# A change to a kernel

A Trainium2 kernel in Tile. Each change is traced through the code before it is run; then its result is given, and at the end why.

## The inputs

From the reference program:

~~~python
D_MODEL = 1024
BATCH = 1
SEQ = 1024
DEPTH = 2
GRID_W = 64
CTX_LEN = 256
HEAD_DIM = 64
ROPE_THETA = 10000.0
EPS = 1e-6
ATTN_SCALE = HEAD_DIM ** -0.5
Q_BLOCK = 128
ATT_WIDTH = D_MODEL // 2
ATT_HEADS = ATT_WIDTH // HEAD_DIM
ATT_KV_HEADS = ATT_HEADS // 4
ATT_GROUP = ATT_HEADS // ATT_KV_HEADS
ATT_KV_WIDTH = ATT_KV_HEADS * HEAD_DIM
POOL_WINDOWS = (2, 4, 8, 16)
POOL_WIDTH = D_MODEL // 4
POOL_GROUP_DIM = POOL_WIDTH // len(POOL_WINDOWS)
NA_WIDTH = D_MODEL // 4
NA_HEADS = NA_WIDTH // HEAD_DIM
NA_KH_MAX = 8
NA_KW = 16
MIX_WIDTH = ATT_WIDTH + POOL_WIDTH + NA_WIDTH
IN_SPLITS = (ATT_WIDTH, ATT_KV_WIDTH, ATT_KV_WIDTH, ATT_WIDTH,
             POOL_WIDTH, POOL_WIDTH,
             NA_WIDTH, NA_WIDTH, NA_WIDTH, NA_WIDTH)
IN_OFFSETS = tuple(int(o) for o in np.cumsum((0,) + IN_SPLITS))
IN_WIDTH = IN_OFFSETS[-1]
SPLIT_POINTS = IN_OFFSETS[1:-1]
kernel_name = "hybrid_parallel_heads_diffusion_block"
_drawn_inputs = setup_inputs
def setup_inputs(seed: int = 0) -> dict:
    key = jax.random.key(seed)
    ks = jax.random.split(key, 16)
    f32 = jnp.float32
    n = lambda k, shape: jax.random.normal(k, shape, f32)
    return {
        "x": n(ks[0], (BATCH, SEQ, D_MODEL)),
        "c": n(ks[1], (BATCH, D_MODEL)),
        "ctx": n(ks[2], (BATCH, CTX_LEN, D_MODEL)),
        "c_ctx": n(ks[3], (D_MODEL,)),
        "norm_gain": 1.0 + 0.02 * n(ks[4], (DEPTH, D_MODEL)),
        "w_mod": 0.5 * D_MODEL ** -0.5 * n(ks[5], (DEPTH, D_MODEL, 3 * D_MODEL)),
        "b_mod": 0.02 * n(ks[6], (DEPTH, 3 * D_MODEL)),
        "w_in": D_MODEL ** -0.5 * n(ks[7], (DEPTH, D_MODEL, IN_WIDTH)),
        "att_q_gain": 1.0 + 0.02 * n(ks[8], (DEPTH, HEAD_DIM)),
        "att_k_gain": 1.0 + 0.02 * n(ks[9], (DEPTH, HEAD_DIM)),
        "pool_w": POOL_GROUP_DIM ** -0.5 * n(ks[10], (DEPTH, len(POOL_WINDOWS), POOL_GROUP_DIM, POOL_GROUP_DIM)),
        "pool_scale": 1.0 + 0.02 * n(ks[11], (DEPTH, POOL_WIDTH)),
        "na_q_gain": 1.0 + 0.02 * n(ks[12], (DEPTH, HEAD_DIM)),
        "na_k_gain": 1.0 + 0.02 * n(ks[13], (DEPTH, HEAD_DIM)),
        "na_rpb": 0.1 * n(ks[14], (DEPTH, NA_HEADS, 2 * NA_KH_MAX - 1, 2 * NA_KW - 1)),
        "w_out": MIX_WIDTH ** -0.5 * n(ks[15], (DEPTH, MIX_WIDTH, D_MODEL)),
    }
def setup_inputs(seed=0):
    import zlib
    import numpy as np
    out = dict(_drawn_inputs(seed))
    spreads = {}
    factors = {'ctx': 5.203,
     'norm_gain': 8.0,
     'b_mod': 4.77,
     'att_q_gain': 8.0,
     'att_k_gain': 8.0,
     'pool_scale': 8.0,
     'na_q_gain': 8.0,
     'na_k_gain': 8.0,
     'na_rpb': 28.187}
    for name, (base, spread) in spreads.items():
        noise = np.random.default_rng([zlib.crc32(name.encode()), seed]).standard_normal(out[name].shape)
        drawn = base * np.exp(spread * noise) if base else spread * noise
        out[name] = __import__('jax').numpy.asarray(drawn.astype(out[name].dtype))
    for name, factor in factors.items():
        out[name] = (out[name] * factor).astype(out[name].dtype)
    return out
~~~

## The kernel

This version passes the check below. Parts that the changes do not touch are left out, as marked.

~~~python
from contextlib import ExitStack
import concourse.bass as bass
import concourse.tile as tile
from concourse import mybir
from concourse._compat import with_exitstack
F32 = mybir.dt.float32
F32R = mybir.dt.float32r
BF16 = mybir.dt.bfloat16
AF = mybir.ActivationFunctionType
ALU = mybir.AluOpType
AX = mybir.AxisListType
PSUM = bass.MemoryType.PSUM
DRAM = bass.MemoryType.DRAM
P = 128
D = 1024
SEQ = 1024
CTX = 256
NT = SEQ + CTX
DEPTH = 2
KT = D // P
NTL = SEQ // P
NTT = NT // P
HD = 64
EPS = 1e-6
NEG = -1e30
PB = 7
QB = 7
GA_SHIFTS = [[(), (0, 1), (2, 3), ()], [(4, 5), (6, 7), (8, 9), ()], [(10, 11), (12, 13), (14, 15), ()], [(16, 17), (18, 19), (), ()], [(), (), (), ()]]
C_AQ, C_AK, C_AG, C_BZ, C_NQ, C_NV, C_NG = 0, 512, 768, 1280, 1792, 2304, 2560
POOL_W = (2, 4, 8, 16)
RPB_PAD = 64
RPB_H = 15 * 31
RPB_S = 2 * RPB_PAD + DEPTH * 4 * RPB_H
def na_keys(j):
    if j < 2:
        return 0, 4, 6 - 2 * j
    if j < 6:
        return j - 2, 5, None
    return 4, 4, 14 - 2 * j
class _Env:
    pass
class _Lag:
    def __init__(self):
        self.q = []
    def later(self, k, fn):
        self.q.append((k, fn))
    def tick(self):
        due = [fn for k, fn in self.q if k <= 0]
        self.q = [(k - 1, fn) for k, fn in self.q if k > 0]
        for fn in due:
            fn()
    def flush(self):
        while self.q:
            self.tick()
@with_exitstack
# ... lines 56 to 62 left out
):
    nc = tc.nc
    PE, ACT, DVE, POOL, SP = nc.tensor, nc.scalar, nc.vector, nc.gpsimd, nc.sync
    def pool(name, bufs=1, space=None, side=None):
        kw = {}
        if space is not None:
            kw["space"] = space
        if space is not DRAM:
            kw["reuse_waits"] = "tile"
        if side is not None:
            kw["side"] = side
        return tc.tile_pool(name=name, bufs=bufs, **kw)
# ... lines 75 to 77 left out
    const = ctx.enter_context(pool("const"))
    small = ctx.enter_context(pool("small", 4))
    pss = ctx.enter_context(pool("pss", 1, PSUM))
    ps_b = [pss.tile([P, 512], F32, name=f"ps_b{i}") for i in range(3)]
    ps_c = pss.tile([P, 512], F32, name="ps_c")
# ... lines 83 to 85 left out
    def use_banks(kind):
        wide.px.close()
        wp_ = wide.px.enter_context(pool(f"psw{wide.b}_{wide.n}", 1, PSUM))
        n, w = (4, 512) if kind == "one" else (2, 1024)
        wide.t = [wp_.tile([P, w], F32, name=f"ps_w{i}") for i in range(n)]
    def ps_wide(name):
        wide.n += 1
        return wide.t[wide.n % len(wide.t)]
    ps_pair = ps_bank = ps_wide
    def ps_one(name):
        wide.b += 1
        return ps_b[wide.b % 3]
    def ps_acc(name):
        return ps_c
    def dt_(shape, name, dt=F32):
        return dram.tile(shape, dt, name=name)
    modd = [dt_([2, 3 * D], f"modd{l}") for l in range(DEPTH)]
    rpbd = dt_([64, RPB_S], "rpbd")
    xs = dt_([NTT, P, D], "xs")
    qad = dt_([4, 2, P, NT], "qad")
    kad = dt_([1, 2, P, NT], "kad")
    qnd = dt_([2, 2, P, NT], "qnd")
    knd = dt_([2, 2, P, NT], "knd")
    agd = dt_([4, P, SEQ], "agd")
    agc = dt_([2, P, 512], "agc")
    ngd = dt_([NTT, P, 256], "ngd")
    upd = dt_([2, P, NT], "upd")
    ident = const.tile([P, P], F32, name="ident")
    SP.dma_start(out=ident, in_=k_ident)
    ones = const.tile([P, 64], F32, name="ones")
    DVE.memset(ones, 1.0)
    onec = const.tile([P, 1], F32, name="onec")
    DVE.memset(onec, 1.0)
    cmask = const.tile([P, 64], F32, name="cmask")
    SP.dma_start(out=cmask, in_=k_mask)
    edge = const.tile([P, 2, 16], F32, name="edge")
    gcol = const.tile([P, 4, DEPTH], F32, name="gcol")
    def load_gains():
        for i, g in enumerate((na_k_gain, att_k_gain, att_q_gain, na_q_gain)):
            for hf in range(2):
                SP.dma_start(out=gcol[hf * 64:(hf + 1) * 64, i, :], in_=g.rearrange("l d -> d l"))
        DVE.tensor_scalar(out=gcol[:, 2:4], in0=gcol[:, 2:4], scalar1=0.125, scalar2=None, op0=ALU.mult)
    hh = const.tile([P, KT, NT], F32R, name="hh")
    hl = const.tile([P, KT, NT], F32R, name="hl")
    cvec = const.tile([P, KT, 2], F32, name="cvec")
    acol = const.tile([P, DEPTH, 2, KT], F32, name="acol")
    bcol = const.tile([P, DEPTH, 2, KT], F32, name="bcol")
    nbcol = const.tile([P, DEPTH, 2, KT], F32, name="nbcol")
    def rsqrt(v, n, tag):
        t = small.tile([P, n], F32, tag=tag + "t", name="rs_t")
        y = small.tile([P, n], F32, tag=tag + "y", name="rs_y")
        a = small.tile([P, n], F32, tag=tag + "a", name="rs_a")
        ACT.activation(out=t, in_=v, func=AF.Ln)
        ACT.activation(out=y, in_=t, func=AF.Exp, scale=-0.5)
        DVE.tensor_tensor(out=a, in0=y, in1=y, op=ALU.mult)
        DVE.scalar_tensor_tensor(out=a, in0=a, scalar=-0.5, in1=v, op0=ALU.mult, op1=ALU.mult)
        DVE.scalar_tensor_tensor(out=y, in0=a, scalar=1.5, in1=y, op0=ALU.add, op1=ALU.mult)
        return y
    def sigmoid(dst, src):
        ACT.activation(out=dst, in_=src, func=AF.Exp, scale=-1.0)
        ACT.activation(out=dst, in_=dst, func=AF.Ln, bias=onec)
        ACT.activation(out=dst, in_=dst, func=AF.Exp, scale=-1.0)
    def mod_part(l, c0, wpool, wbufs):
        st = _Env()
        def step(k):
            if k == 0:
                st.b = wpool.tile([P, 256], F32, name="bmod")
# ... lines 153 to 156 left out
            t = wpool.tile([P, D], F32, name="wmod", bufs=wbufs)
# ... lines 158 to 161 left out
            if k == KT - 1:
                m = wpool.tile([P, 256], F32, name="msb")
# ... lines 164 to 168 left out
    def mod_cols(l):
        g = small.tile([P, KT], F32, tag="gcol", name="gcol")
        SP.dma_start(out=g, in_=norm_gain[l].rearrange("(k p) -> p k", p=P))
        for v in range(2):
            SP.dma_start(out=bcol[:, l, v, :], in_=modd[l][v, 0:D].rearrange("(k p) -> p k", p=P))
            s = small.tile([P, KT], F32, tag="scol", name="scol")
            SP.dma_start(out=s, in_=modd[l][v, D:2 * D].rearrange("(k p) -> p k", p=P))
            DVE.scalar_tensor_tensor(out=acol[:, l, v, :], in0=s, scalar=1.0, in1=g, op0=ALU.add, op1=ALU.mult)
            DVE.tensor_scalar(out=nbcol[:, l, v, :], in0=bcol[:, l, v, :], scalar1=-1.0, scalar2=None, op0=ALU.mult)
    def rows3(t):
        return t.rearrange("p (k c) -> p k c", c=P)
    def h_norm(n, hp=None):
        ss = small.tile([P, 4], F32, tag="lnss", name="lnss")
        xts, outs = [], []
        def add(xt):
            o = rows3(hp.tile([P, D], F32, name="xn", bufs=4)) if hp else hl[:, :, NTL * P:(NTL + 1) * P]
            i = len(xts)
            xts.append(xt)
            outs.append(o if hp else xt)
            ACT.activation(out=o, in_=xt, func=AF.Square, accum_out=ss[:, i:i + 1])
        def done():
            vv = small.tile([P, 4], F32, tag="lnv", name="lnv")
            DVE.tensor_scalar(out=vv[:, :n], in0=ss[:, :n], scalar1=1.0 / D, scalar2=EPS, op0=ALU.mult, op1=ALU.add)
            y = rsqrt(vv[:, :n], n, "ln")
            for i, xt in enumerate(xts):
                DVE.tensor_scalar(out=outs[i], in0=xt, scalar1=y[:, i:i + 1], scalar2=None, op0=ALU.mult)
            return outs
        return add, done
    def h_norm_all(xts):
        add, done = h_norm(len(xts))
        for xt in xts:
            add(xt)
        return done()
    def h_steps(l, t0, xns, hp, tname="htmp"):
# ... lines 203 to 205 left out
        def step(k):
            ps = ps_one("ps_ht")
            for i in range(n):
                PE.transpose(ps[:, i * P:(i + 1) * P], xns[i][:, k, :], ident)
            a, b, nb = acol[:, l, v, k:k + 1], bcol[:, l, v, k:k + 1], nbcol[:, l, v, k:k + 1]
            dst = hh[:, k, t0 * P:t0 * P + w]
            ACT.activation(out=dst, in_=ps[:, :w], func=AF.Identity, scale=a, bias=b)
            tmp = hp.tile([P, 512], F32, name=tname, bufs=2)
            POOL.tensor_scalar(out=tmp[:, :w], in0=dst.bitcast(F32), scalar1=1.0, scalar2=nb, op0=ALU.mult, op1=ALU.add)
            DVE.scalar_tensor_tensor(out=hl[:, k, t0 * P:t0 * P + w], in0=ps[:, :w], scalar=a, in1=tmp[:, :w],
                                     op0=ALU.mult, op1=ALU.subtract)
        return [lambda k=k: step(k) for k in range(KT)]
    def x_rows(t):
        return x[0, t * P:(t + 1) * P, :] if t < NTL else ctx_in[0, (t - NTL) * P:(t - NTL + 1) * P, :]
    def split_w(pair, raw, cols):
        ACT.activation(out=pair[0][:, cols], in_=raw, func=AF.Copy)
        DVE.tensor_tensor(out=pair[1][:, cols], in0=raw, in1=pair[0][:, cols].bitcast(F32), op=ALU.subtract)
    CHUNKS = ((0, 4), (4, 4), (8, 2))
# ... lines 224 to 230 left out
    def load_x(t0, n, tiles):
        for i, xt in enumerate(tiles):
            SP.dma_start(out=xt, in_=rows3(x_rows(t0 + i)))
        return tiles
    x0 = load_x(0, 4, [rows3(pm.tile([P, D], F32, name="xt", bufs=8)) for _ in range(4)])
    vrow = pm.tile([40, P], F32, name="vrow")
    for r, v in ((0, c[0]), (8, c_ctx), (16, norm_gain[0]), (24, b_mod[0, 0:2 * D])):
        v = v.rearrange("(k p) -> k p", p=P)
        SP.dma_start(out=vrow[r:r + v.shape[0]], in_=v)
    sel = pm.tile([P, 2], F32, name="sel")
    SP.dma_start(out=sel, in_=k_sel)
    def mod_load(j):
        blk = stg.tile([P, KT, 256], F32, name="wmod", bufs=4)
        for i in range(2):
            SP.dma_start(out=blk[:, :, i * P:(i + 1) * P],
                         in_=w_mod[0, :, i * D + j * P:i * D + (j + 1) * P].rearrange("(k p) c -> p k c", p=P))
        return blk
    def mod_rows(blk):
        ps = ps_acc("ps_mod")
        for k in range(KT):
            g = k % 4 * 32
            PE.matmul(ps[g:g + 32, 0:256], csel[:, k, :], blk[:, k, :], start=(k < 4), stop=(k >= 4))
        m = pm.tile([P, 256], F32, name="mrows", bufs=2)
        ACT.activation(out=m, in_=ps[:, 0:256], func=AF.Copy)
        return m
    def mod_set(j, m):
        ps = ps_one("ps_sel")
        for i in range(2):
            PE.matmul(ps[:, 2 * i:2 * i + 2], m[:, i * P:(i + 1) * P], sel, start=True, stop=True)
        DVE.tensor_scalar(out=acol[:, 0, :, j], in0=ps[:, 2:4], scalar1=vcol[:, 32 + j:33 + j], scalar2=vcol[:, 16 + j:17 + j],
                          op0=ALU.add, op1=ALU.mult)
        DVE.tensor_scalar(out=bcol[:, 0, :, j], in0=ps[:, 0:2], scalar1=vcol[:, 24 + j:25 + j], scalar2=None, op0=ALU.add)
        DVE.tensor_scalar(out=nbcol[:, 0, :, j], in0=bcol[:, 0, :, j], scalar1=-1.0, scalar2=None, op0=ALU.mult)
# ... lines 264 to 266 left out
    vcol = pm.tile([P, 40], F32, name="vcol")
    DVE.tensor_copy(vcol, ps[:, 0:40])
    DVE.tensor_scalar(out=vcol[:, 32:40], in0=vcol[:, 32:40], scalar1=1.0, scalar2=None, op0=ALU.add)
    csig = pm.tile([P, 16], F32, name="csig")
    sigmoid(csig, vcol[:, 0:16])
    for v in range(2):
        DVE.tensor_tensor(out=cvec[:, :, v], in0=vcol[:, v * KT:(v + 1) * KT], in1=csig[:, v * KT:(v + 1) * KT], op=ALU.mult)
    csel = pm.tile([P, KT, 32], F32, name="csel")
# ... lines 275 to 277 left out
    def emit_bias(kz):
        z = kz.tile([64, RPB_PAD], F32, name="rpbz")
        DVE.memset(z, 0.0)
        SP.dma_start(out=rpbd[:, 0:RPB_PAD], in_=z)
        SP.dma_start(out=rpbd[:, RPB_S - RPB_PAD:], in_=z)
        SP.dma_start(out=rpbd[:, RPB_PAD:RPB_S - RPB_PAD],
                     in_=na_rpb.rearrange("l h a b -> (l h a b)").unsqueeze(0).to_broadcast([64, DEPTH * 4 * RPB_H]))
    def head(src, h, kind, cols):
        return src[h // 2, kind, h % 2 * 64:(h % 2 + 1) * 64, cols]
    def load_parts(t, src, h, cols, top=0):
        for kind in range(2):
            i = kind ^ top
            SP.dma_start(out=t[i * 64:(i + 1) * 64].bitcast(F32), in_=head(src, h, kind, cols))
    for l in range(DEPTH):
        last = l == DEPTH - 1
# ... lines 293 to 302 left out
        def fill(n=1):
            for _ in range(n):
                if todo:
                    todo.pop(0)()
        def load_w_tile(cols, k):
            wh = wp.tile([P, 512], F32R, name="wh", bufs=9)
            wl = wp.tile([P, 512], F32R, name="wl", bufs=9)
            raw = wp.tile([P, 512], F32, name="wraw", bufs=4)
            o = 0
            for c0, w in cols:
                SP.dma_start(out=raw[:, o:o + w], in_=w_in[l, k * P:(k + 1) * P, c0:c0 + w])
                o += w
            split_w((wh, wl), raw[:, :o], slice(0, o))
            return wh, wl
        def load_w(cols):
            return [load_w_tile(cols, k) for k in range(KT)]
        def proj_tok(W, t, n, off=0):
            ps = ps_bank("ps_tok")
            ts_ = slice(t * P, (t + 1) * P)
            for k in range(KT):
                wh, wl = W[k]
                a, b = hh[:, k, ts_], hl[:, k, ts_]
                PE.matmul(ps[:, :n], a, wh[:, off:off + n], start=(k == 0), stop=False)
                PE.matmul(ps[:, :n], a, wl[:, off:off + n], start=False, stop=False)
                PE.matmul(ps[:, :n], b, wh[:, off:off + n], start=False, stop=(k == KT - 1))
            return ps
        def feat_step(ps, W, k, f, t0, n):
            wh, wl = W[k]
            fs, ts_ = slice(f * P, (f + 1) * P), slice(t0, t0 + n)
            PE.matmul(ps[:, :n], wh[:, fs], hh[:, k, ts_], start=(k == 0), stop=False)
            PE.matmul(ps[:, :n], wh[:, fs], hl[:, k, ts_], start=False, stop=False)
            PE.matmul(ps[:, :n], wl[:, fs], hh[:, k, ts_], start=False, stop=(k == KT - 1))
        def proj_feat(W, f, t0, n, bank=None):
            ps = (bank or ps_bank)("ps_feat")
            for k in range(KT):
                feat_step(ps, W, k, f, t0, n)
            return ps
        def silu_to(dst, ps, n, s=None):
            s = s or wp.tile([P, 512], F32, name="sig", bufs=2)
            sigmoid(s[:, :n], ps)
            DVE.tensor_tensor(out=dst, in0=ps, in1=s[:, :n], op=ALU.mult)
        ntok = SEQ if last else NT
        L = ntok + (24 if last else 32)
        streams = [(0, 8, SEQ)] + ([] if last else [(SEQ, 24 + SEQ, CTX)])
        def pool_mix(f):
            z = zt[:, f]
            sa = pb.tile([P, NT + 32], F32, name="sa", tag="sa")
            sb = pb.tile([P, NT + 32], F32, name="sb", tag="sb")
            pl = pb.tile([P, NT], F32, name="pl")
# ... lines 352 to 366 left out
        def pool_out(f, pl):
            wbd = pb.tile([P, P], F32, name="wbd", bufs=2)
# ... lines 369 to 371 left out
            psc = pb.tile([P, 1], F32, name="psc", bufs=2)
# ... lines 373 to 379 left out
        def pool_in(f, t0, n, ps):
            if f < 2:
                o = t0 + (8 if t0 < SEQ else 24)
                ACT.activation(out=zt[:, f, o:o + n], in_=ps[:, :n], func=AF.Copy)
            else:
                silu_to(ub[:, f - 2, t0:t0 + n], ps[:, :n], n)
        if l:
            W = early_w + [load_w_tile([(C_BZ, 512)], k) for k in range(2, KT)]
# ... lines 388 to 403 left out
        else:
            W = []
            banks = [ps_bank("ps_feat") for _ in range(4)]
            rows = None
            x1 = [rows3(pm.tile([P, D], F32, name="xt", bufs=8)) for _ in range(4)]
            for j in range(KT + 4):
# ... lines 410 to 425 left out
                if j == KT:
                    SP.dma_start(out=edge, in_=k_edge)
                    x2 = load_x(NTL, 2, [rows3(pm.tile([P, D], F32, name="xt", bufs=8)) for _ in range(2)])
# ... lines 429 to 439 left out
        if l:
            av = lp.tile([P, NTT, 128], F32, name="av")
        nv = lp.tile([P, NTT, 256], F32, name="nv")
        if not l:
            av = lp.tile([P, NTT, 128], F32, name="av")
# ... lines 445 to 447 left out
        zt = pb.tile([P, 2, NT + 32], F32, name="zt")
        ub = pb.tile([P, 2, NT], F32, name="ub")
# ... lines 450 to 482 left out
        W = load_w([(C_NG, 256)])
        if l == 0:
            load_gains()
        for t in range(ntq):
            ps = proj_tok(W, t, 256)
            g = wp.tile([P, 512], F32, name="gate", bufs=2)
# ... lines 489 to 496 left out
        W = load_w([(C_AK, 256), (C_NV, 256)])
        ipx = ExitStack()
        def open_ip():
            env.ip = ipx.enter_context(pool(f"ip{l}", side=left))
            ip = env.ip
            cs, sn = [ip.tile([P, NTL, 64], F32, name=n) for n in ("cos", "sin")]
# ... lines 503 to 505 left out
            for nm, gain in (("k", att_k_gain), ("q", att_q_gain)):
                g = ip.tile([P, 64], F32, name="g" + nm)
# ... lines 508 to 510 left out
                ct = ip.tile([P, NTL, 64], F32, name="ct" + nm)
                st = ip.tile([P, NTL, 64], F32, name="st" + nm)
# ... lines 513 to 522 left out
        def qk_norm(ps, nh, t, rope):
            ip = env.ip
            w = nh * 64
            sq = ip.tile([P, 512], F32, name="sq", bufs=2)
            ACT.activation(out=sq[:, :w], in_=ps, func=AF.Square)
            ss = small.tile([P, 8], F32, tag="qss", name="qss")
            DVE.reduce_sum(out=ss[:, :nh], in_=sq[:, :w].rearrange("p (h d) -> p h d", d=64), axis=AX.X)
            v = small.tile([P, 8], F32, tag="qv", name="qv")
            DVE.tensor_scalar(out=v[:, :nh], in0=ss[:, :nh], scalar1=1.0 / HD, scalar2=EPS, op0=ALU.mult, op1=ALU.add)
            y = rsqrt(v[:, :nh], nh, "qk")
            xn = ip.tile([P, 512], F32, name="qkn", bufs=3)
# ... lines 534 to 539 left out
            r = ip.tile([P, 512], F32, name="qkr", bufs=3)
            r2 = ip.tile([P, 512], F32, name="qkr2", bufs=1)
# ... lines 542 to 553 left out
        def qk_store(xr, np_, t, gain, dst):
# ... lines 555 to 557 left out
            hi = env.ip.tile([P, 4, P], F32R, name="qkhi", bufs=3)
            lo = env.ip.tile([P, 4, P], F32R, name="qklo", bufs=3)
# ... lines 560 to 579 left out
        W = load_w([(C_AQ, 512)])
# ... lines 581 to 587 left out
        W = load_w([(C_NQ, 512)])
# ... lines 589 to 600 left out
        W = load_w([(C_AG, 512)])
        gates = []
        def gate_tok(t):
            ps = proj_tok(W, t, 512)
            g = wp.tile([P, 512], F32, name="gate", bufs=2)
            silu_to(g, ps, 512)
            SP.dma_start(out=agc[t - NTL], in_=g)
        def gate_out(ps, f, t0, n, s=None):
            g = s or wp.tile([P, 512], F32, name="gate", bufs=2)
            silu_to(g, ps, 512, s)
            SP.dma_start(out=agd[f, :, t0:t0 + n], in_=g)
        def gate_feat(f, t0, n):
            gate_out(proj_feat(W, f, t0, n, ps_one if f == 3 else None), f, t0, n)
# ... lines 614 to 623 left out
        ak_ = akx.enter_context(pool(f"attk{l}", side=left))
        tab_bufs = [(ak_.tile([P, 14, 64], F32, name=f"ntab{i}"), ak_.tile([P, 10, 64], F32, name=f"itab{i}")) for i in range(2)]
        def kst():
            return ak_.tile([P, NT], F32R, name="kst", bufs=6)
        def load_high(src, h):
            k1 = kst()
            for i in range(2):
                SP.dma_start(out=k1[i * 64:(i + 1) * 64].bitcast(F32), in_=head(src, h, 1, slice(0, NT)))
            return k1
        def load_gk(g):
            k1, k2 = load_high(kad, g), kst()
            SP.dma_start(out=k2[64:128].bitcast(F32), in_=head(kad, g, 0, slice(0, NT)))
            POOL.memset(k2[0:64].bitcast(F32), 0.0)
            POOL.memset(k2[0:1].bitcast(F32), 1.0)
            return k1, k2
        def na_table(h):
            T, I = tab_bufs[h % 2]
            for qr in range(2):
                off = RPB_PAD + (l * 4 + h) * RPB_H + (1 - qr) * 31 + 15
                SP.dma_start(out=T[qr * 64:(qr + 1) * 64],
                             in_=bass.AP(rpbd.tensor, rpbd.offset + off, [[RPB_S - 1, 64], [31, 14], [1, 64]]))
            DVE.tensor_tensor(out=T, in0=T, in1=cmask.unsqueeze(1).to_broadcast([P, 14, 64]), op=ALU.add)
        def na_inner(h):
            T, I = tab_bufs[h % 2]
            ACT.activation(out=I, in_=T[:, 2:12], func=AF.Copy)
            POOL.memset(I[0:64, 8:10], NEG)
            POOL.memset(I[64:128, 0:1], NEG)
            POOL.memset(I[64:128, 9:10], NEG)
        def load_nq(h, c0, n):
            t = ak_.tile([P, 512], F32R, name="nq", tag="q", bufs=QB)
            load_parts(t[:, :n], qnd, h, slice(c0, c0 + n), 1 - h % 2)
            return t
        cur = {}
        def na_keys_load(pr):
            heads = (2 * pr, 2 * pr + 1)
            k1 = [load_high(knd, h) for h in heads]
            k2 = kst()
            SP.dma_start(out=k2.bitcast(F32), in_=knd[pr, 0])
            cur["k", pr] = [(k1[hi], k2[hi * 64:(hi + 1) * 64]) for hi in range(2)]
        def na_q(pr, cc):
            cur["q", pr, cc] = [load_nq(2 * pr + hi, cc * 512, 512 if cc < 2 else 256) for hi in range(2)]
# ... lines 665 to 670 left out
        def store_u(f, t0, n, u, eng=DVE):
            dst = hh[:, f, t0:t0 + n]
            ACT.activation(out=dst, in_=u, func=AF.Copy)
            eng.tensor_tensor(out=hl[:, f, t0:t0 + n], in0=u, in1=dst.bitcast(F32), op=ALU.subtract)
        def pool_u(f, t0, n):
            u = ap_.tile([P, 512], F32, name="fin", tag="fin", bufs=4)
            SP.dma_start(out=u[:, :n], in_=upd[f, :, t0:t0 + n])
            store_u(4 + f, t0, n, u[:, :n])
        def pair_unit(t, f, qs, ks, kbase, vs, k0, nk, tabs, gsrc):
# ... lines 680 to 685 left out
            def scores(hi):
                q1, q2 = qs(hi)
                k1, k2 = ks[hi]
                S = ps_pair("ps_s")
                segs = [(base, k0 * P, 512 - base), (512, k0 * P + 512 - base, 256)] if nk else []
                segs.append((768, SEQ, 256))
                for o, kc, n in segs:
                    kc -= kbase
                    PE.matmul(S[:, o:o + n], q1, k1[:, kc:kc + n], start=True, stop=False)
                    PE.matmul(S[:, o:o + n], q2, k2[:, kc:kc + n], start=False, stop=True)
                m = small.tile([P, 1], F32, tag="m2", name="m2")
                DVE.reduce_max(out=m, in_=S[:, 768:1024], axis=AX.X)
                if nk:
                    m1 = small.tile([P, 1], F32, tag="m1", name="m1")
                    DVE.tensor_tensor_reduce(out=S[:, base:768], in0=S[:, base:768], in1=tabs[hi], scale=1.0, scalar=m,
                                             op0=ALU.add, op1=ALU.max, accum_out=m1)
                    m = m1
                nm = small.tile([P, 1], F32, tag="nm", name="nm")
                DVE.tensor_scalar(out=nm, in0=m, scalar1=-1.0, scalar2=None, op0=ALU.mult)
                st.s[hi] = S, nm
            def weights(hi):
                if hi == 0:
                    st.gate = ap_.tile([P, P], F32, name="ngate", bufs=3)
                    SP.dma_start(out=st.gate, in_=gsrc)
                    st.rg = ap_.tile([P, P], F32, name="rg", bufs=3)
                S, nm = st.s[hi]
                p = ap_.tile([P, 1024], F32, name="prob", tag="prob", bufs=PB)
                sm = small.tile([P, 1], F32, tag="sm", name="sm")
                ACT.activation(out=p[:, base:1024], in_=S[:, base:1024], func=AF.Exp, bias=nm, accum_out=sm)
                r = small.tile([P, 1], F32, tag="rr", name="rr")
# ... lines 716 to 719 left out
            def transposes(hi):
                p = st.p[hi]
                blocks = [p[:, base + i * P:base + (i + 1) * P] for i in range(nt)] + ([st.rg] if hi else [])
                pt = ap_.tile([P, 1024], F32, name="probt", tag="prob", bufs=PB)
                for i0 in range(0, len(blocks), 4):
                    part = blocks[i0:i0 + 4]
                    T = ps_one("ps_t")
                    for i, b in enumerate(part):
                        PE.transpose(T[:, i * P:(i + 1) * P], b, ident)
                    o = pt[:, i0 * P:(i0 + len(part)) * P]
                    ACT.activation(out=o, in_=T[:, :len(part) * P], func=AF.Copy)
                st.pt[hi] = pt
            def values():
                o_ps = ps_acc("ps_o")
                for i, kt in enumerate(tiles):
                    for hi in range(2):
                        PE.matmul(o_ps[hi * 64:(hi + 1) * 64, 0:P], vs(hi, kt), st.pt[hi][:, i * P:(i + 1) * P],
                                  start=(i == 0), stop=(i == nt - 1))
                u = ap_.tile([P, P], F32, name="una", bufs=2)
                DVE.tensor_tensor(out=u, in0=o_ps[:, 0:P], in1=st.pt[1][:, nt * P:(nt + 1) * P], op=ALU.mult)
                store_u(f, t * P, P, u, POOL)
            return scores, weights, transposes, values
        units, before = [], {}
        for h in range(2):
            before[3 + h] = [lambda h=h: na_inner(h)]
        def early(i, fn):
            before.setdefault(max(i, 0), []).append(fn)
        order = [0, 1, 6, 7, 4, 5, 2, 3] + list(range(NTL, ntq))
        for pr in range(2):
            s0 = len(units)
            units += [("n", pr, t) for t in order]
            early(s0, lambda pr=pr: na_q(pr, 1))
            if not last:
                early(s0 + 4, lambda pr=pr: na_q(pr, 2))
            if pr == 0:
                early(s0 + 2, lambda: na_keys_load(1))
                for h in range(2):
                    early(s0 + 5 + h, lambda h=h: na_table(2 + h))
                early(len(units) - 1, lambda: na_q(1, 0))
                for h in range(2):
                    early(len(units) + 1 + h, lambda h=h: na_inner(2 + h))
            else:
                early(s0 + 4, lambda: gk(0))
        if not last:
            for g in range(2):
                for pr in range(2):
                    early(len(units) - 2, lambda f=2 * g + pr: ctx_q(f))
                    units += [("c", 2 * g + pr, t) for t in range(NTL, NTT)]
        early(len(units) - 4, lambda: gk(1))
        for i, (f, (t0, n)) in enumerate([(f, c) for f in range(2) for c in chunks]):
            early(2 + 2 * i, lambda f=f, t0=t0, n=n: pool_u(f, t0, n))
        def ctx_q(f):
            cur["cq", f] = []
            for hi in range(2):
                t2 = ap_.tile([P, 2, CTX], F32R, name="cq", tag="fin", bufs=4)
                load_parts(t2[:, 0], qad, 2 * f + hi, slice(SEQ, NT))
                POOL.memset(t2[0:64, 1].bitcast(F32), 0.0)
                SP.dma_start(out=t2[64:128, 1].bitcast(F32), in_=head(qad, 2 * f + hi, 1, slice(SEQ, NT)))
                cur["cq", f].append(t2)
        def make_unit(kind, pr, t):
            if kind == "n":
                cc = t // 4
                qt = cur["q", pr, cc]
                ts_ = slice((t - 4 * cc) * P, (t - 4 * cc + 1) * P)
                if t < NTL:
                    k0, nk, tr = na_keys(t)
                    tabs = [[b.rearrange("p a k -> p (a k)") for b in tb] for tb in tab_bufs]
                    tb = [tabs[hi][1] if tr is None else tabs[hi][0][:, tr * 64:tr * 64 + nk * P] for hi in range(2)]
                else:
                    k0, nk, tb = 0, 0, None
                return pair_unit(t, 6 + pr, lambda hi: (qt[hi][:, ts_], qt[hi][hi * 64:(hi + 1) * 64, ts_]), cur["k", pr], 0,
                                 lambda hi, kt: nv[:, kt, (2 * pr + hi) * 64:(2 * pr + hi + 1) * 64], k0, nk, tb,
                                 ngd[t, :, pr * P:(pr + 1) * P])
            f, g = pr, pr // 2
            cq = cur["cq", f]
            ts_ = slice((t - NTL) * P, (t - NTL + 1) * P)
            return pair_unit(t, f, lambda hi: (cq[hi][:, 0, ts_], cq[hi][:, 1, ts_]), [gk(g)] * 2, 0,
                             lambda hi, kt: av[:, kt, g * 64:(g + 1) * 64], 0, 0, None,
                             agc[t - NTL, :, f * P:(f + 1) * P])
        gks = {}
        def gk(g):
            if g not in gks:
                gks[g] = load_gk(g)
            return gks[g]
        def ga_unit(cc, g, pr):
            f = 2 * g + pr
            cs = slice(cc * 512, (cc + 1) * 512)
            st = _Env()
            st.q1, st.q2, st.mx = [None] * 2, [None] * 2, [None] * 2
            st.p, st.acc = {}, [None] * 2
            def shift(i):
                hi, j = divmod(i, 10)
                if j == 0:
                    for lst in (st.q1, st.q2):
                        lst[hi] = ak_.tile([P, 512], F32R, name="gq", tag="q", bufs=QB)
                        load_parts(lst[hi], qad, 2 * f + hi, cs)
                    st.mx[hi] = small.tile([P, 4, 3], F32, tag="gmx", name="gmx")
                q1, mx = st.q1[hi], st.mx[hi]
                k1 = gk(g)[0]
                S = ps_one("ps_m")
                if j < 8:
                    qt, half = divmod(j, 2)
                    PE.matmul(S, q1[:, qt * P:(qt + 1) * P], k1[:, half * 512:(half + 1) * 512], start=True, stop=True)
                    DVE.reduce_max(out=mx[:, qt, half:half + 1], in_=S, axis=AX.X)
                    return
                q0 = 2 * (j - 8)
                for i in range(2):
                    PE.matmul(S[:, i * 256:(i + 1) * 256], q1[:, (q0 + i) * P:(q0 + i + 1) * P], k1[:, SEQ:NT], start=True, stop=True)
                DVE.reduce_max(out=mx[:, q0:q0 + 2, 2], in_=S.rearrange("p (a b) -> p a b", a=2), axis=AX.X)
                if j < 9:
                    return
                nn = small.tile([P, 4], F32R, tag="gnn", name="gnn")
                DVE.tensor_reduce(out=nn, in_=mx, op=ALU.max, axis=AX.X, negate=True)
                row = dt_([1, 512], "gmrow")
                SP.dma_start(out=row.rearrange("o (i p) -> (o p) i", p=P), in_=nn.bitcast(F32))
                SP.dma_start(out=st.q2[hi][0:1, :].bitcast(F32), in_=row)
            def scores(hi, kp):
                k1, k2 = gk(g)
                S = ps_pair("ps_st").rearrange("p (a b) -> p a b", a=2)
                for i in range(2):
                    kc = slice((2 * kp + i) * P, (2 * kp + i + 1) * P)
                    PE.matmul(S[:, i, :], k1[:, kc], st.q1[hi], start=True, stop=False)
                    PE.matmul(S[:, i, :], k2[:, kc], st.q2[hi], start=False, stop=True)
                p = ap_.tile([P, 2, 512], F32, name="gp", tag="prob", bufs=PB)
                ACT.activation(out=p, in_=S, func=AF.Exp)
                st.p[hi, kp] = p
                pf = p.rearrange("p a b -> p (a b)")
                if kp == 1:
                    st.acc[hi] = ap_.tile([P, 1024], F32, name="gacc", tag="prob", bufs=PB)
                    POOL.tensor_tensor(out=st.acc[hi], in0=st.p[hi, 0].rearrange("p a b -> p (a b)"), in1=pf, op=ALU.add)
                elif kp > 1:
                    eng = DVE if kp == 4 else POOL
                    eng.tensor_tensor(out=st.acc[hi], in0=st.acc[hi], in1=pf, op=ALU.add)
                if kp == 4:
                    DVE.tensor_tensor(out=st.acc[hi][:, 0:512], in0=st.acc[hi][:, 0:512], in1=st.acc[hi][:, 512:1024], op=ALU.add)
            def values(kp, i):
                if kp == 0 and i == 0:
                    st.o = ps_acc("ps_go")
                kt = 2 * kp + i
                for hi in range(2):
                    PE.matmul(st.o[hi * 64:(hi + 1) * 64, :], av[:, kt, g * 64:(g + 1) * 64], st.p[hi, kp][:, i, :],
                              start=(kt == 0), stop=(kt == NTT - 1))
                if kt == NTT - 1:
                    st.osb = ap_.tile([P, 512], F32, name="gosb", tag="fin", bufs=4)
                    ACT.activation(out=st.osb, in_=st.o, func=AF.Copy)
            def finish():
                s_ps = ps_one("ps_gs")
                for hi in range(2):
                    PE.matmul(s_ps[hi * 64:(hi + 1) * 64, :], ones, st.acc[hi][:, 0:512], start=True, stop=True)
                gt = ap_.tile([P, 512], F32, name="ggate", tag="fin", bufs=4)
                SP.dma_start(out=gt, in_=agd[f, :, cs])
                r0 = ap_.tile([P, 512], F32, name="gr0", tag="fin", bufs=4)
                ACT.activation(out=r0, in_=s_ps, func=AF.Ln)
                ACT.activation(out=r0, in_=r0, func=AF.Exp, scale=-1.0)
                t1 = ap_.tile([P, 512], F32, name="gt1", tag="fin", bufs=4)
                DVE.tensor_tensor(out=t1, in0=s_ps, in1=r0, op=ALU.mult)
# ... lines 876 to 879 left out
            return shift, scores, values, finish
        gunits = [ga_unit(cc, g, pr) for cc in range(2) for g in range(2) for pr in range(2)]
        NS = 20
        shifts = [lambda i=i: gunits[0][0](i) for i in range(NS)]
        use_banks("pair")
        first = make_unit(*units[0])
        for hi in range(2):
            first[0](hi)
# ... lines 888 to 893 left out
        prev = [None, None]
        nun = len(units)
        for n, u in enumerate(units + [None, None]):
            for fn in before.get(n, ()):
# ... lines 898 to 900 left out
            for hi in range(2):
                if fns and n:
                    fns[0](hi)
                if p1:
# ... lines 905 to 907 left out
                if hi == 0 and shifts and n >= nun - (7 if last else 10):
                    shifts.pop(0)()
            for _ in range(2 if last and n >= nun - 1 else 1):
                if shifts and n >= nun - (7 if last else 10):
                    shifts.pop(0)()
# ... lines 913 to 917 left out
        while shifts:
            shifts.pop(0)()
        wo = [(pre.tile([P, D], F32R, name="woh0"), pre.tile([P, D], F32R, name="wol0"))]
        for i in range(2):
            raw = pre.tile([P, 512], F32, name="woraw")
            SP.dma_start(out=raw, in_=w_out[l, 0:P, i * 512:(i + 1) * 512])
            split_w(wo[0], raw, slice(i * 512, (i + 1) * 512))
        nu = len(gunits)
        for i in range(nu):
            shift, scores, values, finish = gunits[i]
            pv = gunits[i - 1] if i else None
            nx = gunits[i + 1] if i + 1 < nu else None
            for kp in range(5):
                m = GA_SHIFTS[kp] if nx else [()] * 4
                lagv = None
                if kp:
                    lagv = lambda h, kp=kp: values(kp - 1, h)
                elif pv:
                    lagv = lambda h: pv[2](4, h)
                scores(0, kp)
                for j in m[0]:
                    nx[0](j)
# ... lines 940 to 942 left out
                for j in m[1]:
                    nx[0](j)
                scores(1, kp)
                for j in m[2]:
                    nx[0](j)
                for j in m[3]:
                    nx[0](j)
                if kp == 2 and pv:
                    pv[3]()
        gunits[-1][2](4, 0)
        gunits[-1][2](4, 1)
        akx.close()
        lay.close()
        opx, oprx = ExitStack(), ExitStack()
        op = opx.enter_context(pool(f"op{l}", side=left))
        def wo_tiles(k):
            return op.tile([P, D], F32R, name=f"woh{k}"), op.tile([P, D], F32R, name=f"wol{k}")
        if l:
            wo += [wo_tiles(k) for k in range(1, KT)]
            raws = [op.tile([P, D], F32, name=f"woraw{i}") for i in range(3)][::-1]
        else:
            raws = [op.tile([P, D], F32, name=f"woraw{i}") for i in range(2)]
            w7 = wo_tiles(KT - 1)
            wo += [wo_tiles(k) for k in range(1, KT - 1)] + [w7]
            raws.append(op.tile([P, D], F32, name="woraw2"))
        def load_wo(k):
            raw = raws[(k - 1) % 3]
            SP.dma_start(out=raw, in_=w_out[l, k * P:(k + 1) * P, :])
            split_w(wo[k], raw, slice(0, D))
        for k in range(1, 3):
            load_wo(k)
        gunits[-1][3]()
        attx.close()
        opr = oprx.enter_context(pool(f"opr{l}", side=right))
        for k in range(3, KT):
            load_wo(k)
        gb = opr.tile([P, D], F32, name="gateb")
        y = opr.tile([P, D], F32, name="yg")
        def proj_out(t):
            ps = ps_pair("ps_y").rearrange("p (a b) -> p a b", a=2)
            ts_ = slice(t * P, (t + 1) * P)
            def step(k):
                oh, ol = wo[k]
                a, b = hh[:, k, ts_], hl[:, k, ts_]
                for i2 in range(2):
                    cs = slice(i2 * 512, (i2 + 1) * 512)
                    PE.matmul(ps[:, i2, :], a, oh[:, cs], start=(k == 0), stop=False)
                    PE.matmul(ps[:, i2, :], a, ol[:, cs], start=False, stop=False)
                for i2 in range(2):
                    PE.matmul(ps[:, i2, :], b, oh[:, i2 * 512:(i2 + 1) * 512], start=False, stop=(k == KT - 1))
            return ps.rearrange("p a b -> p (a b)"), step
        ochunks = CHUNKS[:2] if last else (CHUNKS[2],) + CHUNKS[:2]
        todo = []
        pair = None
        for t0, n in ochunks:
            if t0 != 4:
                SP.dma_start(out=gb, in_=modd[l][0 if t0 < NTL else 1, 2 * D:3 * D].unsqueeze(0).to_broadcast([P, D]))
            if not last:
                add, done = h_norm(n, opr)
            for i in range(n):
                t = t0 + i
                ts_ = slice(t * P, (t + 1) * P)
                xt = opr.tile([P, D], F32, name="xr", bufs=4)
                SP.dma_start(out=xt, in_=x_rows(t) if l == 0 else xs[t])
                if pair is None:
                    pair = [proj_out(t + i2) for i2 in range(2)]
                    for k in range(KT):
                        for _, f in pair:
                            f(k)
                    ps = pair.pop(0)[0]
                elif pair:
                    ps = pair.pop(0)[0]
                elif last and t == NTL - 1:
                    for c0, w in ((0, 512), (512, 256), (768, 256)):
                        ps, cs = ps_one("ps_y"), slice(c0, c0 + w)
                        for k in range(KT):
                            a, b = hh[:, k, ts_], hl[:, k, ts_]
                            PE.matmul(ps[:, :w], a, wo[k][0][:, cs], start=(k == 0), stop=False)
                            PE.matmul(ps[:, :w], a, wo[k][1][:, cs], start=False, stop=False)
                            PE.matmul(ps[:, :w], b, wo[k][0][:, cs], start=False, stop=(k == KT - 1))
                        DVE.tensor_tensor(out=y[:, cs], in0=ps[:, :w], in1=gb[:, cs], op=ALU.mult)
                        DVE.tensor_tensor(out=xt[:, cs], in0=xt[:, cs], in1=y[:, cs], op=ALU.add)
                        SP.dma_start(out=out[0, ts_, cs], in_=xt[:, cs])
                    continue
                else:
                    ps, f = proj_out(t)
                    for k in range(KT):
                        f(k)
                        if todo and k in ((5, 6, 7) if i == 0 else (0, 2, 4, 6)):
                            todo.pop(0)()
                        if not last and t == NTL - 1 and k == 3:
                            early_w = []
                            for j in range(2):
                                w2 = pre.tile([P, D], F32R, name=("woh0", "wol0")[j])
                                w2 = w2[:, 0:512], w2[:, 512:1024]
                                raw = pre.tile([P, 512], F32, name="woraw")
                                SP.dma_start(out=raw, in_=w_in[l + 1, j * P:(j + 1) * P, C_BZ:C_BZ + 512])
                                split_w(w2, raw, slice(0, 512))
                                early_w.append(w2)
                DVE.tensor_tensor(out=y, in0=ps, in1=gb, op=ALU.mult)
                DVE.tensor_tensor(out=xt, in0=xt, in1=y, op=ALU.add)
# ... lines 1044 to 1054 left out
def _constants():
    import numpy as np
    ident = np.eye(P, dtype=np.float32)
# ... lines 1058 to 1070 left out
    mask = np.tile(np.where(okc, 0.0, NEG).astype(np.float32), (2, 1))
# ... lines 1072 to 1080 left out
_INS = ['x', 'c', 'ctx', 'c_ctx', 'norm_gain', 'w_mod', 'b_mod', 'w_in', 'att_q_gain', 'att_k_gain',
        'pool_w', 'pool_scale', 'na_q_gain', 'na_k_gain', 'na_rpb', 'w_out']
_OUTS = [((1, 1024, 1024), 'float32')]
def kernel(**inputs):
# ... lines 1085 to 1091 left out
    for name in _INS:
        a = _np.ascontiguousarray(inputs[name])
        arrays[f"in_{name}_dram"] = a
        args.append(nc.dram_tensor(f"in_{name}_dram", a.shape, _mybir.dt.from_np(a.dtype), kind="ExternalInput").ap())
    for name, a in _constants().items():
        arrays[f"in_{name}_dram"] = a
        args.append(nc.dram_tensor(f"in_{name}_dram", a.shape, _mybir.dt.from_np(a.dtype), kind="ExternalInput").ap())
    for i, (shape, dtype) in enumerate(_OUTS):
        dt = _mybir.dt.from_np(_np.dtype(dtype))
        args.append(nc.dram_tensor(f"out_{i}_dram", shape, dt, kind="ExternalOutput").ap())
# ... lines 1102 to 1107 left out
~~~

## The check

Each version is built for the chip and then run in the instruction-level simulator with its race detector on. The run must end, and the outputs must be finite and agree with the reference within bounds. A version can fail by a data race, a semaphore race, a deadlock, NaN or inf, wrong values, a read of memory that it has not written, or a refusal by the build. The simulator fills memory that was never written with NaN and refuses most reads of bytes that still belong to an earlier tile. Tile gives a tile its slot at its first write; tiles of one tag take their slots in the order in which the code first writes them, while other ready work may be reordered; a deadlock over slots is found when the kernel is built.

## Change 1, to the kernel above

~~~diff
--- before.py
+++ after.py
@@ -24,8 +24,8 @@
 EPS = 1e-6
 NEG = -1e30
 PB = 7
-QB = 7
-GA_SHIFTS = [[(), (0, 1), (2, 3), ()], [(4, 5), (6, 7), (8, 9), ()], [(10, 11), (12, 13), (14, 15), ()], [(16, 17), (18, 19), (), ()], [(), (), (), ()]]
+QB = 6
+GA_AHEAD = 8
 C_AQ, C_AK, C_AG, C_BZ, C_NQ, C_NV, C_NG = 0, 512, 768, 1280, 1792, 2304, 2560
 POOL_W = (2, 4, 8, 16)
 RPB_PAD = 64
@@ -805,16 +805,21 @@
             f = 2 * g + pr
             cs = slice(cc * 512, (cc + 1) * 512)
             st = _Env()
-            st.q1, st.q2, st.mx = [None] * 2, [None] * 2, [None] * 2
+            st.q1, st.q2 = (hh[:, f, cs], hl[:, f, cs]), [None] * 2
             st.p, st.acc = {}, [None] * 2
+            def load():
+                for hi in range(2):
+                    load_parts(st.q1[hi], qad, 2 * f + hi, cs)
+            def load2():
+                for hi in range(2):
+                    st.q2[hi] = ak_.tile([P, 512], F32R, name="gq", tag="q", bufs=QB)
+                    load_parts(st.q2[hi], qad, 2 * f + hi, cs)
             def shift(i):
                 hi, j = divmod(i, 10)
-                if j == 0:
-                    for lst in (st.q1, st.q2):
-                        lst[hi] = ak_.tile([P, 512], F32R, name="gq", tag="q", bufs=QB)
-                        load_parts(lst[hi], qad, 2 * f + hi, cs)
-                    st.mx[hi] = small.tile([P, 4, 3], F32, tag="gmx", name="gmx")
-                q1, mx = st.q1[hi], st.mx[hi]
+                if i == 0:
+                    load2()
+                    st.mx = small.tile([P, 2, 4, 3], F32, tag="gmx", name="gmx")
+                q1, mx = st.q1[hi], st.mx[:, hi]
                 k1 = gk(g)[0]
                 S = ps_one("ps_m")
                 if j < 8:
@@ -826,13 +831,17 @@
                 for i in range(2):
                     PE.matmul(S[:, i * 256:(i + 1) * 256], q1[:, (q0 + i) * P:(q0 + i + 1) * P], k1[:, SEQ:NT], start=True, stop=True)
                 DVE.reduce_max(out=mx[:, q0:q0 + 2, 2], in_=S.rearrange("p (a b) -> p a b", a=2), axis=AX.X)
-                if j < 9:
-                    return
-                nn = small.tile([P, 4], F32R, tag="gnn", name="gnn")
-                DVE.tensor_reduce(out=nn, in_=mx, op=ALU.max, axis=AX.X, negate=True)
-                row = dt_([1, 512], "gmrow")
-                SP.dma_start(out=row.rearrange("o (i p) -> (o p) i", p=P), in_=nn.bitcast(F32))
-                SP.dma_start(out=st.q2[hi][0:1, :].bitcast(F32), in_=row)
+                if hi and j == 9:
+                    st.nn = small.tile([P, 8], F32, tag="gnn", name="gnn")
+                    DVE.tensor_reduce(out=st.nn, in_=st.mx.rearrange("p h q k -> p (h q) k"), op=ALU.max, axis=AX.X, negate=True)
+            def shift_rows():
+                T = ps_one("ps_mt")
+                PE.transpose(T[0:8, 0:P], st.nn, ident)
+                r = ak_.tile([8, P], F32R, name="gmr", bufs=2)
+                ACT.activation(out=r, in_=T[0:8, 0:P], func=AF.Copy)
+                for hi in range(2):
+                    SP.dma_start(out=st.q2[hi][0:1, :].rearrange("o (i p) -> o i p", p=P).bitcast(F32),
+                                 in_=r[4 * hi:4 * hi + 4, :].bitcast(F32))
             def scores(hi, kp):
                 k1, k2 = gk(g)
                 S = ps_pair("ps_st").rearrange("p (a b) -> p a b", a=2)
@@ -877,10 +886,15 @@
                 POOL.tensor_tensor(out=gt, in0=gt, in1=st.osb, op=ALU.mult)
                 DVE.scalar_tensor_tensor(out=t1, in0=t1, scalar=-1.0, in1=gt, op0=ALU.mult, op1=ALU.mult)
                 store_u(f, cc * 512, 512, t1)
-            return shift, scores, values, finish
+            return shift, scores, values, finish, load, shift_rows
         gunits = [ga_unit(cc, g, pr) for cc in range(2) for g in range(2) for pr in range(2)]
-        NS = 20
-        shifts = [lambda i=i: gunits[0][0](i) for i in range(NS)]
+        shifts = []
+        for i, u in enumerate(gunits):
+            own = [lambda u=u, j=j: u[0](j) for j in range(20)]
+            shifts += own[:2] + ([gunits[i - 1][5]] if i else []) + own[2:]
+        shifts.append(gunits[-1][5])
+        for i in range(2):
+            early(len(units) - 12, gunits[i][4])
         use_banks("pair")
         first = make_unit(*units[0])
         for hi in range(2):
@@ -893,6 +907,13 @@
         ap_ = attx.enter_context(pool(f"attp{l}", side=right))
         prev = [None, None]
         nun = len(units)
+        NA_SHIFTS = 10
+        n_ahead = 23 + GA_AHEAD
+        def shift_step(n, least=0):
+            for _ in range(n):
+                if len(shifts) > least:
+                    shifts.pop(0)()
+        n_all = len(shifts)
         for n, u in enumerate(units + [None, None]):
             for fn in before.get(n, ()):
                 fn()
@@ -905,18 +926,15 @@
                     p1[2](hi)
                 if fns:
                     fns[1](hi)
-                if hi == 0 and shifts and n >= nun - (7 if last else 10):
-                    shifts.pop(0)()
-            for _ in range(2 if last and n >= nun - 1 else 1):
-                if shifts and n >= nun - (7 if last else 10):
-                    shifts.pop(0)()
+                if hi == 0 and n >= nun - NA_SHIFTS:
+                    shift_step(1)
+            shift_step(2 if n >= nun - 2 else 1 if n >= nun - NA_SHIFTS else 0)
             if n == 1:
                 gate_out(ps_gate, *last_gate, tab_bufs[0][1].rearrange("p a k -> p (a k)")[:, 0:512])
             if p2:
                 p2[3]()
             prev = [fns, p1]
-        while shifts:
-            shifts.pop(0)()
+        shift_step(n_ahead - (n_all - len(shifts)))
         wo = [(pre.tile([P, D], F32R, name="woh0"), pre.tile([P, D], F32R, name="wol0"))]
         for i in range(2):
             raw = pre.tile([P, 512], F32, name="woraw")
@@ -924,29 +942,24 @@
             split_w(wo[0], raw, slice(i * 512, (i + 1) * 512))
         nu = len(gunits)
         for i in range(nu):
-            shift, scores, values, finish = gunits[i]
+            _, scores, values, finish, _, _ = gunits[i]
             pv = gunits[i - 1] if i else None
-            nx = gunits[i + 1] if i + 1 < nu else None
+            if i + 2 < nu:
+                gunits[i + 2][4]()
             for kp in range(5):
-                m = GA_SHIFTS[kp] if nx else [()] * 4
                 lagv = None
                 if kp:
                     lagv = lambda h, kp=kp: values(kp - 1, h)
                 elif pv:
                     lagv = lambda h: pv[2](4, h)
                 scores(0, kp)
-                for j in m[0]:
-                    nx[0](j)
+                shift_step(1)
                 if lagv:
                     lagv(0)
                     lagv(1)
-                for j in m[1]:
-                    nx[0](j)
+                shift_step(2 if kp == 4 else 1)
                 scores(1, kp)
-                for j in m[2]:
-                    nx[0](j)
-                for j in m[3]:
-                    nx[0](j)
+                shift_step(2)
                 if kp == 2 and pv:
                     pv[3]()
         gunits[-1][2](4, 0)
~~~

### Trace

1. The hunks, in order.
 - Constants: `QB` 7→6, `GA_SHIFTS` removed, `GA_AHEAD = 8` added.
 - `ga_unit` start: `st.q1` becomes `(hh[:, f, cs], hl[:, f, cs])`. `load` fills it from `qad`. `load2` allocates two tag "q" tiles. `gmx` becomes [P,2,4,3].
 - `ga_unit` reduction: `gnn` is now one [P,8] F32 tile. New `shift_rows` does a PE transpose into a `ps_b` bank, an ACT copy to `gmr` [8,P], and two DMAs into row 0 of `q2`. The DRAM bounce `gmrow` goes.
 - One `shifts` list now covers all eight units. Loads 0 and 1 go to `early(len(units) - 12, ...)`.
 - NA loop: shifts start at `nun - NA_SHIFTS` = nun-10, then `shift_step(n_ahead - ...)` with n_ahead = 31.
 - Main loop: `gunits[i + 2][4]()`, with 4 steps per kp and 5 at kp 4.

2. Does `q1` in hh/hl overwrite live data? Units (cc,g,pr) give f = 0..3 and cs = 0:512 or 512:1024, so the eight regions are distinct. Context units store `store_u(f, t * P, P, ...)` with t = 8, 9, which is columns 1024..1279. NA stores go to f = 6, 7 and pool stores to 4, 5. All of these are disjoint. The old projection input is last read by projections written before the loop, as far as printed (lines 614-623, 888-893 and 898-900 are left out). The first load is at n=4 (last layer, 16 units) or n=16 (28 units), after the n==1 gate output, which reads only `ps_gate`.

3. Is `q1` overwritten before its last read? `finish` of unit i runs as `pv[3]()` in unit i+1 at kp 2 and writes the same hh/hl region. Every `scores` of unit i and every shift matmul of unit i is earlier in the code, and Tile orders the write after those tracked reads. `proj_out` reads later and sees u, not q.

4. Are the loads before the shifts? In `shifts`, unit 0 owns indices 0..19, and unit j≥1 starts at 20+21(j-1). `rows(i)` sits at 22+21i, and the last one is 20+21·7 = 167, so there are 168 entries. Unit i+2 begins at 41+21i. Popped at the start of unit i is 31+21i, since a unit pops 4·4+5 = 21. So `gunits[i + 2][4]()` at the start of unit i precedes own0 of i+2 by ten steps. Units 0 and 1 load at nun-12, before nun-10.

5. Is row 0 of `q2` written before `scores`? Unit i needs 23+21i popped; 31+21i are. For i=0, n = nun-10..nun-3 pop 2 each (16) and nun-2..nun+1 pop 3 each (12), giving 28; the call after the loop adds 3, giving 31. For i=7 the list of 168 is already empty (31+147 = 178). That holds for first, middle and last trips.

6. Tag "q" with 6 slots. In the main loop, units i, i+1 and i+2 hold 2 each, 6 in all; own0 of i+3 is at 62+21i, after unit i's 52+21i.
 - Last layer: na(0,0), na(0,1) and g0 (n=6) make 6. na(1,0) at n=7 takes what na(0,1) frees after order position 5. na(1,1) follows the release of na(0,0) after unit 7. g1 comes at index 20, in n=15, and na(1,1) is free after unit 13.
 - Layer 0: g0 at n=18 takes na(1,1), free after unit 15.

7. Does the earlier start deadlock on `kst` (6 slots)? In the last layer, shift 0 runs at n=6 and calls `gk(0)` lazily, while pair 0 and pair 1 keys hold all six. Pair 0 keys are still read by unit 7's scores, which the code writes later. So the shift matmul waits for those scores, and the reverse path must be checked.
 - Unit 7's scores use wide tiles freed by unit 6's exp.
 - p(6,1) can take the slot of p(5,0), freed by `transposes(0)` of unit 5.
 - pt(5,1), written before it, has 7+1 blocks, so two `ps_b` banks, and shift 0 holds the third.
 - None of these reads `gk(0)` or the bank of shift 0. Small tags with 4 slots reach back two units.
 - The scores are ready work that may be scheduled ahead of the blocked shift. No cycle appears in the printed lines.
 - Layer 0 calls `gk(0)` at n=14, after units 0..9.

8. `gmx`: qt 0..3 with half 0 and 1 fill columns 0 and 1; j = 8, 9 fill column 2, for both hi. All 24 values are written before the reduce at hi=1, j=9. `st.nn` column is 4·hi+q. At most about two of each tile are live against four slots, and `own[:2]` separates the reduce from `rows`.

9. Transpose legality: `in_` is [128,8] F32 with `ident` [128,128] F32, and out [8,128] F32 lies in one PSUM bank. The PSUM page has transposes write the input dtype, so F32 fits. ACT reads exactly `T[0:8, 0:P]`, all written, and writes F32R to SBUF. The bank's other users are ordered by Tile on its tracked accesses.

10. Row DMA: the destination is one partition as [1,4,128]; the source is four partitions by 128. Element order agrees: query q·128+p is read from `r[4*hi+q, p]`. The ranks differ (3 against 2, a leading size of 1); the Trainium skill does not say whether the builder minds. Both sides have 512 elements in the same order, and the source keeps partitions in dim 0. The destination steps only inside its partition, as the SBUF page demands. Its overlap with `load_parts` rows 0:64 is a tracked write after write on one tile.

11. Values: `k2` row 0 is 1 and rows 1..63 are 0, so row 0 of `q2` adds -max. One shift serves numerator and sum, so F32R rounding of it cancels. Low-precision output in the reduce has gone, since `st.nn` is F32.

12. Space: tag "q" drops a 2 KiB slot; `gmr` adds two of 512 B, and `gmx` and `gnn` add a few hundred bytes. Growth is negative.

13. No fault follows from the printed lines. The riskiest access is `q1` living in hh/hl, closed by disjoint (f, cs) regions and by `finish` coming after the last `scores`. The remaining doubts are the [1,4,128] against [4,128] DMA (a build refusal) and the `kst` slot wait in step 7. A pass is the likeliest result.

Verdict before the run: it passes the check (chance of passing: 77 in 100).

### Result

The version deadlocked.

~~~text
DeadlockException: Deadlock detected!
Tile kst_11153 (needed by I-11154, InstDMACopy from kernel.py::631) is waiting for a slot of tag 'kst' (without tag= or offset=, a tile's tag is its name) of pool 'attk1' (bufs=6); all of that tag's slots are held by kst_10455, kst_10458, kst_10461, kst_10775, kst_10778, kst_10781.
Tile nq_11299 (needed by I-11300, InstDMACopy from kernel.py::290) is waiting for a slot of tag 'q' of pool 'attk1' (bufs=6); all of that tag's slots are held by gq_11146, gq_11149, nq_10463, nq_10466, nq_11211, nq_11214.
Tile ngate_11416 (needed by I-11417, InstDMACopy from kernel.py::709) is waiting for a slot of tag 'ngate' (without tag= or offset=, a tile's tag is its name) of pool 'attp1' (bufs=3); all of that tag's slots are held by ngate_11137, ngate_11239, ngate_11331.
If the tiles on a line above must be live at the same time, raise bufs= for their tag or give some of them another tag.
  line 1115, in kernel: with _tile.TileContext(nc) as tc:
~~~

## Trying a fix

In pool attk1 the first key tile of `gk(0)`, kst_11153, finds all six slots taken: pair 0's keys (10455, 10458, 10461) and pair 1's (10775, 10778, 10781). With 16 units, `NA_SHIFTS = 10` puts shift 0 at n=6, but pair 0's keys and nq_10463, nq_10466 are read until unit 7's `scores` at n=7. ngate_11137, unit 6's, is also still held, so `weights(1)` of unit 6, written just after shift 0, never finished: likely the blocked shift held back later work on its engines. The other two lines follow. Shift 0, the first compute that reads `gk(0)`, should come after unit 7's `scores`. Starting the last layer's shifts at n=8 supplies that without more `kst` slots; layer 0 starts at n=18, after its pair 0 ends at n=9.

~~~diff
--- before.py
+++ after.py
@@ -908,5 +908,5 @@
         prev = [None, None]
         nun = len(units)
-        NA_SHIFTS = 10
+        NA_SHIFTS = 8 if last else 10
         n_ahead = 23 + GA_AHEAD
         def shift_step(n, least=0):
~~~

At n=8 pair 0's last reads are already written, so two of its three `kst` slots serve `gk(0)`, and nq_10463 and nq_10466 give their slots to the first `gq` pair. The loop then pops 12+6+6 = 24 steps and the call after it 7, still 31; index 20 falls at n=16, after unit 13. `gk(1)` still waits for unit 15, as in the passing version. The remaining risk is a value or race fault in `shift_rows` that the build failure hid. Chance of passing: 80 in 100.

The patched version passed the check.

The pass confirms that starting at n=8 clears all three waits, and that the row DMAs and `shift_rows` pass the check; nothing was run on a chip. That unit 6's `weights(1)` "never finished" rests on left-out lines 716 to 719, where the gate is likely read. The patch cures the fault. In the last layer it gives up the shift steps that the change had placed at n=6 and n=7; the steps keep their order and start at n=8.

## Why change 1 failed

A tile of a full tag gets its slot only when the last readers of an earlier tile are done, so those readers should be written before any compute that needs the new tile and can hold them back. The first half rests on the check's account of slots and on the message; the second half is the safe order, because that account says only that other ready work may be reordered, not that it will be. The message does not name the instruction that holds the order.

Before the change, `n >= nun - (7 if last else 10)` started the last layer's shifts at n=9, behind the last reader of pair 0's keys.

On a chip. The build stops while the instructions are being ordered, so no program exists and nothing reaches a chip.

The trace in hindsight. Step 7 reached the place and closed it wrongly. It saw that the shift waits for unit 7's scores, then wrote "The scores are ready work that may be scheduled ahead of the blocked shift." The predicted pass rested on that "may". Step 13 kept the `kst` wait as a doubt, but its "No fault follows from the printed lines" and its choice of `q1` as the riskiest access were wrong. The search for a reverse path looked at banks, `prob` slots and small tags. It did not allow for compute work staying behind the blocked shift, which the held tiles suggest but the message does not state.

The unchanged `early(s0 + 4, lambda: gk(0))`, with `s0` equal to 8, plans the load for n=12, and the removed condition had the first lazy call at n=9. Both lie after unit 7; the new start lay before it. Of the whole iterations, n=8 is the earliest that does not, because the `hi == 0` step at n=7 comes before unit 7's second `scores`.

Step 6's 'q' count holds: the waiting 'q' tile is by its place in the ids likely of na(1,1), which step 6 tied to unit 7. Step 10's doubt about the [1,4,128] row DMA was no fault under this check, since the patched version keeps that DMA and passed.

To carry over. When a change moves work earlier, find the first write of each tile that it brings forward, lazy calls such as `gk` included, and where the tag is full check that the last readers of the slots it needs are written before the compute that uses the new tiles. Do not close a full tag on the hope that later-written readers will be scheduled first.
